# A change to a kernel

A Trainium2 kernel in Tile for eight cores. Each change is traced through the code before it is run; then its result is given, and at the end why.

## The reference

~~~python
import jax, jax.numpy as jnp
from jax import lax
import numpy as np
D_MODEL = 1024
BATCH = 1
SEQ = 1024
DEPTH = 1
CHUNK = 64
MIX_WIDTH = D_MODEL
CONV_CH = MIX_WIDTH // 2
CONV_WIDTH = 31
CONV_GROUPS = 8
HGRN_WIDTH = MIX_WIDTH - CONV_CH
HGRN_HEADS = 4
HGRN_DK = HGRN_WIDTH // HGRN_HEADS
HGRN_DV = HGRN_WIDTH // HGRN_HEADS
IN_COLS = 2 * CONV_CH + 4 * HGRN_WIDTH
D_FF = 4 * D_MODEL
RMS_EPS = 1e-6
GN_EPS = 1e-5
kernel_name = "hymba_conformer_hgrn2_adaln_block"
def _rms(x, w):
    xf = x.astype(jnp.float32)
    y = xf * lax.rsqrt(jnp.mean(xf * xf, axis=-1, keepdims=True) + RMS_EPS)
    return (y * w.astype(jnp.float32)).astype(x.dtype)
def _conv_mixer(u_val, u_gate, w_dw, b_dw, gn_gain, gn_bias):
    B, S, _ = u_val.shape
    u = u_val * jax.nn.sigmoid(u_gate)
    y = lax.conv_general_dilated(
        u, w_dw[:, None, :].astype(u.dtype), window_strides=(1,),
        padding=[(CONV_WIDTH - 1, 0)],
        dimension_numbers=("NWC", "WIO", "NWC"),
        feature_group_count=CONV_CH) + b_dw
    yf = y.astype(jnp.float32).reshape(B, S, CONV_GROUPS, CONV_CH // CONV_GROUPS)
    mu = jnp.mean(yf, axis=-1, keepdims=True)
    var = jnp.mean(jnp.square(yf - mu), axis=-1, keepdims=True)
    yf = ((yf - mu) * lax.rsqrt(var + GN_EPS)).reshape(B, S, CONV_CH)
    yf = yf * gn_gain.astype(jnp.float32) + gn_bias.astype(jnp.float32)
    return jax.nn.silu(yf).astype(u_val.dtype)
def _hgrn2(q, fl, i, g, lb, g_out):
    B, S, _ = q.shape
    N = S // CHUNK
    f32 = jnp.float32
    qf = jax.nn.silu(q.astype(f32))
    f = lb + (1.0 - lb) * jax.nn.sigmoid(fl.astype(f32))
    logf = jnp.log(f)
    k = 1.0 - f
    v = i.astype(f32)
    def to_chunks(t, d):
        return t.reshape(B, N, CHUNK, HGRN_HEADS, d).transpose(1, 0, 3, 2, 4)
    qc, kc, lc = to_chunks(qf, HGRN_DK), to_chunks(k, HGRN_DK), to_chunks(logf, HGRN_DK)
    vc = to_chunks(v, HGRN_DV)
    causal = jnp.tril(jnp.ones((CHUNK, CHUNK), dtype=bool))
    def step(state, inp):
        qb, kb, vb, lb_ = inp
        cum = jnp.cumsum(lb_, axis=2)
        diff = cum[:, :, :, None, :] - cum[:, :, None, :, :]
        decay = jnp.exp(jnp.where(causal[None, None, :, :, None], diff, -jnp.inf))
        att = jnp.einsum("bhtk,bhsk,bhtsk->bhts", qb, kb, decay)
        o = jnp.einsum("bhts,bhsv->bhtv", att, vb) + \
            jnp.einsum("bhtk,bhkv->bhtv", qb * jnp.exp(cum), state)
        last = cum[:, :, -1:, :]
        state = jnp.exp(last[:, :, 0, :])[..., None] * state + \
            jnp.einsum("bhsk,bhsv->bhkv", kb * jnp.exp(last - cum), vb)
        return state, o
    s0 = jnp.zeros((B, HGRN_HEADS, HGRN_DK, HGRN_DV), f32)
    _, oc = lax.scan(step, s0, (qc, kc, vc, lc))
    o = oc.transpose(1, 0, 3, 2, 4).reshape(B, S, HGRN_HEADS, HGRN_DV)
    o = _rms(o, g_out.reshape(HGRN_HEADS, HGRN_DV))
    o = o * jax.nn.silu(g.astype(f32).reshape(B, S, HGRN_HEADS, HGRN_DV))
    return o.reshape(B, S, HGRN_WIDTH).astype(q.dtype)
def setup_float32(seed: int = 0) -> dict:
    key = jax.random.key(0)
    ks = jax.random.split(key, 20)
    nrm = jax.random.normal
    L, D = DEPTH, D_MODEL
    return {
        "x": nrm(ks[0], (BATCH, SEQ, D), jnp.float32),
        "c": nrm(ks[1], (BATCH, D), jnp.float32),
        "w_ada": nrm(ks[2], (L, D, 6 * D), jnp.float32) * D ** -0.5,
        "b_ada": nrm(ks[3], (L, 6 * D), jnp.float32) * 0.02,
        "lb_logits": nrm(ks[4], (L + 1, HGRN_WIDTH), jnp.float32) * 0.1,
        "g_pre_mix": 1.0 + 0.02 * nrm(ks[5], (L, D), jnp.float32),
        "w_in": nrm(ks[6], (L, D, IN_COLS), jnp.float32) * D ** -0.5,
        "b_in": nrm(ks[7], (L, IN_COLS), jnp.float32) * 0.02,
        "w_dw": nrm(ks[8], (L, CONV_WIDTH, CONV_CH), jnp.float32) * CONV_WIDTH ** -0.5,
        "b_dw": nrm(ks[9], (L, CONV_CH), jnp.float32) * 0.02,
        "gn_gain": 1.0 + 0.02 * nrm(ks[10], (L, CONV_CH), jnp.float32),
        "gn_bias": nrm(ks[11], (L, CONV_CH), jnp.float32) * 0.02,
        "g_hgrn_out": 1.0 + 0.02 * nrm(ks[12], (L, HGRN_WIDTH), jnp.float32),
        "w_out": nrm(ks[13], (L, MIX_WIDTH, D), jnp.float32) * MIX_WIDTH ** -0.5,
        "g_post_mix": 1.0 + 0.02 * nrm(ks[14], (L, D), jnp.float32),
        "g_pre_ffn": 1.0 + 0.02 * nrm(ks[15], (L, D), jnp.float32),
        "w_up": nrm(ks[16], (L, D, D_FF), jnp.float32) * D ** -0.5,
        "w_down": nrm(ks[17], (L, D_FF, D), jnp.float32) * D_FF ** -0.5,
        "g_post_ffn": 1.0 + 0.02 * nrm(ks[18], (L, D), jnp.float32),
    }
def reference_float32(x, c, w_ada, b_ada, lb_logits, g_pre_mix, w_in, b_in, w_dw, b_dw, gn_gain,
              gn_bias, g_hgrn_out, w_out, g_post_mix, g_pre_ffn, w_up, w_down, g_post_ffn):
    lb_all = jnp.cumsum(jax.nn.softmax(lb_logits.astype(jnp.float32), axis=0), axis=0)
    c_act = jax.nn.silu(c)
    for l in range(DEPTH):
        mod = c_act @ w_ada[l] + b_ada[l]
        sh_m, sc_m, gt_m, sh_f, sc_f, gt_f = [m[:, None, :] for m in jnp.split(mod, 6, axis=-1)]
        h = _rms(x, g_pre_mix[l]) * (1.0 + sc_m) + sh_m
        p = h @ w_in[l] + b_in[l]
        o0 = 2 * CONV_CH
        cv = _conv_mixer(p[..., :CONV_CH], p[..., CONV_CH:o0],
                         w_dw[l], b_dw[l], gn_gain[l], gn_bias[l])
        W = HGRN_WIDTH
        hg = _hgrn2(p[..., o0:o0 + W], p[..., o0 + W:o0 + 2 * W],
                    p[..., o0 + 2 * W:o0 + 3 * W], p[..., o0 + 3 * W:o0 + 4 * W],
                    lb_all[l], g_hgrn_out[l])
        y = jnp.concatenate([cv, hg], axis=-1) @ w_out[l]
        x = x + gt_m * _rms(y, g_post_mix[l])
        h = _rms(x, g_pre_ffn[l]) * (1.0 + sc_f) + sh_f
        y = jnp.square(jax.nn.relu(h @ w_up[l])) @ w_down[l]
        x = x + gt_f * _rms(y, g_post_ffn[l])
    return x
_first_inputs = setup_float32
def setup_float32(seed=0):
    import zlib
    import numpy as np
    out = dict(_first_inputs(seed))
    spreads = {}
    factors = {'lb_logits': 8.0,
     'g_pre_mix': 4.89,
     'b_in': 4.216,
     'b_dw': 53.928,
     'gn_gain': 200.0,
     'gn_bias': 200.0,
     'g_hgrn_out': 63.8,
     'g_post_mix': 43.292,
     'g_pre_ffn': 59.916,
     'g_post_ffn': 80.921}
    for name, (base, spread) in spreads.items():
        noise = np.random.default_rng([zlib.crc32(name.encode()), seed]).standard_normal(out[name].shape)
        drawn = base * np.exp(spread * noise) if base else spread * noise
        out[name] = __import__('jax').numpy.asarray(drawn.astype(out[name].dtype))
    for name, factor in factors.items():
        out[name] = (out[name] * factor).astype(out[name].dtype)
    return out
_narrow_inputs = setup_float32
def setup_float32(seed=0):
    out = dict(_narrow_inputs(seed))
    wider = {'gn_gain': 5.5, 'gn_bias': 5.96, 'g_hgrn_out': 3.39, 'g_pre_ffn': 3.09, 'g_post_ffn': 3.58}
    for name, times in wider.items():
        mean = out[name].mean()
        out[name] = (mean + times * (out[name] - mean)).astype(out[name].dtype)
    return out
_drawn_inputs = setup_float32
def setup_float32(seed=0):
    import zlib
    import numpy as np
    out = dict(_drawn_inputs(seed))
    spreads = {}
    factors = {}
    for name, (base, spread) in spreads.items():
        noise = np.random.default_rng([zlib.crc32(name.encode()), seed]).standard_normal(out[name].shape)
        drawn = base * np.exp(spread * noise) if base else spread * noise
        out[name] = __import__('jax').numpy.asarray(drawn.astype(out[name].dtype))
    for name, factor in factors.items():
        out[name] = (out[name] * factor).astype(out[name].dtype)
    return out
def setup_inputs():
    return {k: jnp.asarray(v).astype(jnp.bfloat16) for k, v in setup_float32(0).items()}
def reference(**inputs):
    out = reference_float32(**{k: v.astype(jnp.float32) for k, v in inputs.items()})
    return jax.tree.map(lambda v: v.astype(jnp.bfloat16), out)
~~~

## The kernel

This version passes the check below. Parts that the changes do not touch are left out, as marked.

~~~python
from contextlib import ExitStack
import numpy as np
import ml_dtypes
import concourse.tile as tile
import concourse.bass as bass
from concourse import mybir
from concourse.libnrt import PhysicalAddress, get_dma_mask_from_physical, logical_to_physical_core_id
from concourse.replica_groups import get_hbm_peer
A = mybir.ActivationFunctionType
OP = mybir.AluOpType
BF = mybir.dt.bfloat16
F32 = mybir.dt.float32
U16 = mybir.dt.uint16
I32 = mybir.dt.int32
ALL = [list(range(8))]
ENG = mybir.EngineType
T = 128
H = 32
W = T + H
NB = 8
def input_shard_spec():
    every = ("core_a", "core_b", "hbm")
    return {"c": (None, every), "w_ada": (None, every, None),
            "w_up": (None, None, "hbm"), "w_down": (None, "hbm", None)}
# ... lines 25 to 35 stand in the diff
        rk[r, :, 0] = 0.0 if r == 0 else 1.0
        for j in range(8):
            rk[r, :, 1 + j] = 1.0 if j < r else 0.0
            rk[r, :, 9 + j] = 0.0 if j < r else -1e30
    rank_d = nc.inline_tensor(rk.reshape(1024, 17), name="k_rank")
    with (
        tc.sbuf_pool(name="cst", bufs=1) as cp,
# ... lines 43 to 45 left out
    ):
        def bank(name, shape=(128, 512), dt=F32):
            return psp.tile(list(shape), dt, name=name, tag="b")
        def sb(name, shape, dt=F32, tag=None):
            return cp.tile(list(shape), dt, name=name, tag=tag or name)
# ... lines 51 to 53 left out
        wa1 = sb("wa1", [128, 2048], BF)
        nc.sync.dma_start(out=wa1[:], in_=wada[:, 0:2048])
        win = ins["w_in"][0].rearrange("(k p) f -> p k f", p=128)
        COL = {"uv": 0, "ug": 512, "q": 1024, "fl": 1536, "i": 2048, "g": 2560}
# ... lines 58 to 62 left out
        mod2 = sb("mod2", [128, 8, 32])
        sall = sb("sall", [128, 8, 260], I32)
        cc1 = ctx.enter_context(tc.collective(replica_groups=ALL, shared_outs=[mod1[:], mod2[:], sall[:]], sems=3))
        wdmas = []
        SYNC = mybir.DependencyInfo(mybir.DependencyClass.Sync, mybir.DependencyReason.DATA)
        def wload(dst, src, depth=2, after=None):
            d = nc.sync.dma_start(out=dst, in_=src)
            if after is not None:
                tc.add_manual_dep(d.ins, after.ins.name, SYNC, reason="behind the exchange")
            elif len(wdmas) >= depth:
# ... lines 73 to 79 stand in the diff
        xh = sb("xh", [H, 1024], BF)
        nc.sync.dma_start(out=xh[:], in_=ins["x"][0, bass.ds((pid * 128 + 992) % 1024, H), :])
        def load_in(nm, after=None):
            t = wp.tile([128, 8, 512], BF, name="w_" + nm, tag="w")
            wload(t[:], win[:, :, COL[nm]:COL[nm] + 512], after=after)
            wt[nm] = t
        wout = ins["w_out"][0].rearrange("(k p) f -> p k f", p=128)
# ... lines 87 to 90 left out
        def pload(name, items, eng):
            t = sb(name, [128, 128], BF)
            at, rows = 0, {}
            for nm, ap in items:
                n = ap.shape[0]
                eng.dma_start(out=t[at:at + n, :], in_=ap)
                rows[nm] = (at, at + n)
                at += n
            return t, rows, at
        def pr(nm):
            return ins[nm].rearrange("o (k p) -> (o k) p", p=128)
        wdw = sb("wdw", [31, 512], BF)
        nc.gpsimd.dma_start(out=wdw[:], in_=ins["w_dw"][0])
        pack1, rows1, np1 = pload("pack1", (("b_ada", pr("b_ada")), ("g_pre_mix", pr("g_pre_mix")),
                                            ("lb", pr("lb_logits"))), nc.gpsimd)
        brow = sb("brow", [1, 3584], BF)
        nc.gpsimd.dma_start(out=brow[0:1, 0:3072], in_=ins["b_in"][:, :])
        nc.gpsimd.dma_start(out=brow[0:1, 3072:3584], in_=ins["b_dw"][:, :])
# ... lines 109 to 114 stand in the diff
        nc.vector.memset(omat[:], 1.0 / 128)
        onesm = sb("onesm", [128, 128], BF)
        nc.vector.memset(onesm[:], 1.0)
# ... lines 118 to 124 left out
        kp = sb("kp", [128, NB, 8, 64], BF, tag="kp8")
        nc.vector.memset(kp[:].rearrange("p i c t -> p (i c t)").bitcast(F32), 0.0)
# ... lines 127 to 130 left out
        cps = bank("cps", [128, 1])
        nc.tensor.matmul(cps[:], crow[0:1, :], ones_row[0:1, 0:1], start=True, stop=True)
        ce = sb("ce", [128, 1])
        nc.scalar.activation(ce[:], cps[:], A.Exp, scale=-1.0)
        nc.vector.tensor_scalar(ce[:], ce[:], 1.0, None, op0=OP.add)
# ... lines 136 to 138 left out
        def matvec(w, n, name):
            mp = bank(name, [128, n])
            for f in range(n):
                nc.tensor.matmul(mp[:, f:f + 1], w[:, f * 128:(f + 1) * 128], csil[:], start=True, stop=True)
            ms = sb(name + "_s", [128, n])
            return ms, nc.vector.tensor_copy(ms[:], mp[:])
        m1, m1i = matvec(wa1, 16, "m1")
        def gather(dst, src, i):
            cc1.remote_dma_broadcast_einops(dst[:], src[:], remote_sem=cc1.sems[i], repeat="R p f -> S p R f")
            cc1.wait_inc(cc1.sems[i], 16, acquire=[dst[:]])
        gather(mod1, m1, 0)
        pack2, rows2, np2 = pload("pack2", tuple((nm, pr(nm)) for nm in (
# ... lines 151 to 157 stand in the diff
        ups, dns, wo = [], [], []
        def load_up(j):
            t = wp.tile([128, 8, 512], BF, name=f"up{j}", tag="w")
            wload(t[:], wup[:, :, j * 512:(j + 1) * 512])
            ups.append(t)
        def load_dn(j):
            t = wp.tile([128, 4, 1024], BF, name=f"dn{j}", tag="w")
            wload(t[:], wdn[j])
            dns.append(t)
        def rstd(ssq, n, inv, eps, name):
            t = sb(name, [128, 1])
            nc.scalar.activation(t[0:n], ssq[0:n], A.Ln, bias=eps[0:n], scale=inv)
            nc.scalar.activation(t[0:n], t[0:n], A.Exp, scale=-0.5)
            return t
        junk = sb("junk", [128, 1024], BF)
        junk3 = sb("junk3", [H, 1024], BF, tag="cum")
        ssx = sb("ssx", [128, 2])
        ssh = sb("ssh", [128, 2])
        def ttr(out, a, acc):
            nc.vector.tensor_tensor_reduce(out, a, a, 1.0, 0.0, OP.mult, OP.add, acc)
        KO = (0, 4, 1, 5, 2, 6, 3, 7)
        def ttr2(a, b, acc):
            nc.vector.tensor_tensor_reduce(junk4[:], a, b, 1.0, 0.0, OP.mult, OP.add, acc)
# ... lines 181 to 187 stand in the diff
        nc.vector.tensor_tensor(ssx[:, 0:1], ssx[:, 0:1], ssx[:, 1:2], op=OP.add)
        ttr(junk3[:, 512:1024], xh[:, 512:1024], ssh[0:H, 1:2])
        rsx = rstd(ssx[:, 0:1], 128, 1.0 / 1024, eps6, "rsx")
        nc.vector.tensor_tensor(ssh[0:H, 0:1], ssh[0:H, 0:1], ssh[0:H, 1:2], op=OP.add)
        dgx = sb("dgx", [128, 128], BF)
        nc.vector.tensor_scalar(dgx[:], ident, rsx[:, 0:1], None, op0=OP.mult)
        rsh = rstd(ssh[:, 0:1], H, 1.0 / 1024, eps6, "rsh")
        dgh = sb("dgh", [H, H], BF)
        nc.vector.tensor_scalar(dgh[:], ident[0:H, 0:H], rsh[0:H, 0:1], None, op0=OP.mult)
        par = {}
        def unpack(pk, rows, n):
            pps = bank("pps", [128, n], BF)
            nc.tensor.transpose(pps[:], pk[0:n, :], ident[0:n, 0:n])
            pt = sb(f"par{n}", [128, n])
            nc.vector.tensor_copy(pt[:], pps[:])
            for nm, (x0, x1_) in rows.items():
                par[nm] = pt[:, x0:x1_]
        def P(nm, i=None):
            return par[nm] if i is None else par[nm][:, i:i + 1]
        unpack(pack1, rows1, np1)
        wdp = bank("wdp", [128, 4, 32], BF)
        for c in range(4):
            nc.tensor.transpose(wdp[:, c, 0:31], wdw[:, c * 128:(c + 1) * 128], ident[0:31, 0:31])
# ... lines 211 to 213 left out
        def build_wd(eng, c):
            for j0 in range(0, 31, 8):
                n = min(8, 31 - j0)
                if eng is nc.gpsimd:
                    eng.affine_select(out=wd[:, c, j0:j0 + n], in_=wdT16[:, c, j0:j0 + n, None].to_broadcast([128, n, 128]),
                                      compare_op=OP.is_equal, fill=0.0, base=0, pattern=[[0, n], [-1, 128]],
                                      channel_multiplier=1)
                else:
                    eng.tensor_tensor(wd[:, c, j0:j0 + n], ident[:, None, :].to_broadcast([128, n, 128]),
                                      wdT16[:, c, j0:j0 + n, None].to_broadcast([128, n, 128]), op=OP.mult)
# ... lines 224 to 230 stand in the diff
        xhp = bank("xhp", [128, 8, H])
        for k in range(8):
            nc.tensor.matmul(xhp[:, k, :], xh[:, k * 128:(k + 1) * 128], dgh[:], start=True, stop=True)
        hT = sb("hT", [128, 8, W], BF)
        def modulate():
            bsh, bsc = P("b_ada")[:, 0:8], P("b_ada")[:, 8:16]
            modv = sb("modv", [128, 16])
            nc.vector.tensor_reduce(modv[:], mod1[:].rearrange("p r f -> p f r"), mybir.AxisListType.X, OP.add)
            am = sb("am", [128, 8])
            bm = sb("bm", [128, 8])
            nc.vector.scalar_tensor_tensor(am[:], modv[:, 8:16], 1.0, bsc, op0=OP.add, op1=OP.add)
            nc.vector.tensor_tensor(am[:], am[:], P("g_pre_mix"), op=OP.mult)
            nc.vector.tensor_tensor(bm[:], modv[:, 0:8], bsh, op=OP.add)
            hh = sb("hh", [128, 8, H], F32, tag="yd0")
            nc.vector.tensor_tensor(hh[:], xhp[:], am[:, :, None].to_broadcast([128, 8, H]), op=OP.mult)
            nc.vector.tensor_tensor(hT[:, :, 0:H], hh[:], bm[:, :, None].to_broadcast([128, 8, H]), op=OP.add)
            for k in range(4):
                nc.vector.tensor_scalar(hT[:, k, H:W], xps[0][:, k, :], am[:, k:k + 1], bm[:, k:k + 1],
                                        op0=OP.mult, op1=OP.add)
            for k in range(4, 8):
                nc.scalar.activation(hT[:, k, H:W], xps[1][:, k - 4, :], A.Identity, bias=bm[:, k:k + 1],
                                     scale=am[:, k:k + 1])
        gps = [bank(f"gps{i}", [128, 2, W]) for i in range(2)]
        vps = [bank(f"vps{i}", [128, 2, W]) for i in range(2)]
        def bias_cm(nm, c, out, n, first):
            o = COL[nm] + c * 128
            nc.tensor.matmul(out, brow[0:1, o:o + 128], ones_row[0:1, 0:n], start=first, stop=False,
                             skip_group_check=True)
        def proj_cm(nm, c, out, n):
            for k in range(8):
                nc.tensor.matmul(out, wt[nm][:, k, c * 128:(c + 1) * 128], hT[:, k, W - n:W],
                                 start=False, stop=(k == 7), skip_group_check=True)
        for c in range(4):
# ... lines 264 to 283 stand in the diff
        ue = [sb("ue0", [128, 2, W], F32, tag="xh"), sb("ue1", [128, 2, W])]
        u = sb("u", [128, 4, W], BF)
        fps = [bank(f"fps{i}", [128, 2, T]) for i in range(2)]
        for c in range(4):
            bias_cm("fl", c, fps[c // 2][:, c % 2, :], T, c % 2 == 0)
# ... lines 289 to 296 stand in the diff
            if c % 2:
                i = c // 2
                nc.vector.tensor_tensor(u[:, 2 * i:2 * i + 2, :], vps[i][:], ue[i][:], op=OP.mult)
                nc.vector.tensor_scalar(u[:, 2 * i:2 * i + 2, 0:H], u[:, 2 * i:2 * i + 2, 0:H], rkt[:, 0:1], None,
                                        op0=OP.mult)
        fe = sb("fe", [128, 4, T], F32, tag="fe")
# ... lines 303 to 329 stand in the diff
                             start=(c % 2 == 0), stop=False, skip_group_check=True)
        def conv(c, js=range(31)):
# ... lines 332 to 399 stand in the diff
        yb, yd, ysq, yr, mps, vrs = ({} for _ in range(6))
# ... lines 401 to 416 stand in the diff
                             start=True, stop=True)
        def gn_rs(i):
# ... lines 419 to 481 stand in the diff
        nc.vector.tensor_tensor(lm[:], ldec.rearrange("p j h -> p h j"),
                                rkt[:, None, 1:9].to_broadcast([128, 4, 8]), op=OP.mult)
        for h in range(4):
            nc.vector.tensor_tensor_scan(lp[:, h, :], ones8[:], lm[:, h, :], 0.0, OP.mult, OP.add)
# ... lines 486 to 491 stand in the diff
            sj = sall[:, j, 0:256].bitcast(BF).rearrange("p (h v) -> p h v", h=4)
            if eng is nc.scalar:
                for h in range(4):
                    nc.scalar.activation(gj[:, h, :], sj[:, h, :], A.Copy, scale=lm[:, h, j:j + 1])
            else:
                eng.tensor_tensor(gj[:], sj, lm[:, :, j:j + 1].to_broadcast([128, 4, 128]), op=OP.mult)
# ... lines 498 to 506 stand in the diff
            for c in range(2):
                for i in range(NB):
                    t0 = c * 64 + 8 * i
# ... lines 510 to 552 stand in the diff
                                    compare_op=OP.is_equal, fill=0.0, base=0, pattern=[[0, 8], [-1, 128]],
                                    channel_multiplier=1)
            return dg
        def gate_rows(dg, name, tag):
            out = sb(name, [128, 1024], F32, tag=tag)
            for c in range(2):
                gp = bank(f"{name}_p{c}")
                nc.tensor.matmul(gp[:], onesm[:], dg[:, 4 * c:4 * c + 4, :].rearrange("p k f -> p (k f)"),
# ... lines 561 to 566 stand in the diff
        for i in range(2):
            for h in (2 * i, 2 * i + 1):
                nc.tensor.matmul(ops_[i][:, h % 2, :], v[:, h * 128:(h + 1) * 128], attS[:, h, :],
                                 start=(h % 2 == 0), stop=False, skip_group_check=True)
            for j in range(7):
                for h in (2 * i, 2 * i + 1):
                    nc.tensor.matmul(ops_[i][:, h % 2, :], gjt[j][:, h, :], qx[:, h, :], start=False, stop=(j == 6),
                                     skip_group_check=True)
            nc.scalar.activation(osq[:, hv[i], :], ops_[i][:], A.Square)
        for h in range(4):
            nc.vector.scalar_tensor_tensor(ge[:, h, :], ggp[:, h, :], P("g_hgrn_out", h), ge[:, h, :],
                                           op0=OP.mult, op1=OP.mult)
        y1 = [bank(f"y1{c}") for c in range(2)]
        hgT = sb("hgT", [128, 4, T], BF, tag="ab")
        def yproj(c, ks):
            for k in ks:
                src = cvT[:, k, :] if k < 4 else hgT[:, k - 4, :]
                nc.tensor.matmul(y1[c][:], src, wo[c][:, k, :], start=(k == 0), stop=(k == 7))
        yproj(0, range(2))
        oms = [bank(f"oms{i}", [128, 2, T]) for i in range(2)]
        orr = sb("orr", [128, 4, T], F32, tag="fr1")
        og = sb("og", [128, 4, T], F32, tag="lf")
        for i in range(2):
            nc.tensor.matmul(oms[i][:].rearrange("p c t -> p (c t)"), omat[:],
                             osq[:, hv[i], :].rearrange("p c t -> p (c t)"), start=True, stop=True)
            nc.scalar.activation(orr[:, hv[i], :], oms[i][:], A.Ln, bias=eps6[:])
            nc.scalar.activation(orr[:, hv[i], :], orr[:, hv[i], :], A.Exp, scale=-0.5)
            nc.vector.tensor_tensor(og[:, hv[i], :], ops_[i][:], ge[:, hv[i], :], op=OP.mult)
        for i in range(2):
            nc.vector.tensor_tensor(hgT[:, hv[i], :], og[:, hv[i], :], orr[:, hv[i], :], op=OP.mult)
# ... lines 597 to 604 left out
        tmp = sb("tmp", [128, 1024], BF, tag="cum")
        junk4 = sb("junk4", [128, 512], BF, tag="d2")
        dgt = gate_diag(1, "gtf")
        gtfp = [bank(f"gtf_p{c}") for c in range(2)]
# ... lines 609 to 613 left out
        nc.scalar.activation(junk[:, half[0]], y1[0][:], A.Square, accum_out=s2[:, 0:1])
        nc.scalar.activation(junk[:, half[0]], tmp[:, half[0]], A.Square, accum_out=s2[:, 2:3])
        ttr2(tmp[:, half[0]], xt[:, half[0]], s2[:, 4:5])
        nc.vector.tensor_tensor(tmp[:, half[1]], y1[1][:], gtm[:, half[1]], op=OP.mult)
        nc.scalar.activation(junk[:, half[1]], y1[1][:], A.Square, accum_out=s2[:, 1:2])
        nc.vector.tensor_scalar(s2[:, 0:1], s2[:, 0:1], 1.0 / 1024, 1e-6, op0=OP.mult, op1=OP.add)
        ttr2(tmp[:, half[1]], xt[:, half[1]], s2[:, 5:6])
        rm = sb("rm", [128, 1])
        nc.scalar.activation(rm[:], s2[:, 1:2], A.Ln, bias=s2[:, 0:1], scale=1.0 / 1024)
        nc.scalar.activation(rm[:], rm[:], A.Exp, scale=-0.5)
        ttr2(tmp[:, half[1]], tmp[:, half[1]], s2[:, 3:4])
        nc.vector.tensor_scalar(s2[:, 4:5], s2[:, 4:5], s2[:, 5:6], 2.0, op0=OP.add, op1=OP.mult)
        nc.vector.tensor_tensor(s2[:, 2:3], s2[:, 2:3], s2[:, 3:4], op=OP.add)
        nc.vector.scalar_tensor_tensor(s2[:, 6:7], s2[:, 2:3], rm[:, 0:1], s2[:, 4:5], op0=OP.mult, op1=OP.add)
        nc.vector.scalar_tensor_tensor(s2[:, 6:7], s2[:, 6:7], rm[:, 0:1], ssx[:, 0:1], op0=OP.mult, op1=OP.add)
# ... lines 629 to 632 left out
        nc.vector.tensor_scalar(dgf[:], ident, rf[:, 0:1], None, op0=OP.mult)
        nc.vector.tensor_scalar(dgr[:], ident, rf[:, 0:1], rm[:, 0:1], op0=OP.mult, op1=OP.mult)
        hps = [bank(f"hps{g}", [128, 4, T]) for g in range(2)]
        for n, (src, dg) in enumerate(((xt, dgf), (tmp, dgr))):
            for k in KO:
                nc.tensor.matmul(hps[k // 4][:, k % 4, :], src[:, k * 128:(k + 1) * 128], dg[:],
                                 start=(n == 0 and k % 4 == 0), stop=(n == 1), skip_group_check=True)
# ... lines 640 to 642 left out
        for k in range(4):
            nc.vector.tensor_scalar(h2[:, k, :], hps[0][:, k, :], af[:, k:k + 1], bfv[:, k:k + 1],
                                    op0=OP.mult, op1=OP.add)
            h2i = nc.scalar.activation(h2[:, k + 4, :], hps[1][:, k, :], A.Identity, bias=bfv[:, k + 4:k + 5],
                                       scale=af[:, k + 4:k + 5])
        gtf = sb("gtf", [128, 1024], F32, tag="wa1")
        for c in range(2):
            nc.scalar.activation(gtf[:, half[c]], gtfp[c][:], A.Copy)
        nc.gpsimd.tensor_tensor(x1[:], tmp[:], rm[:, 0:1].to_broadcast([128, 1024]), op=OP.mult)
        nc.gpsimd.tensor_tensor(x1[:], x1[:], xt[:], op=OP.add)
        h2p = sb("h2p", [128, 8, T], BF, tag="qe")
        yrecv = sb("yrecv", [128, 1024], BF, tag="dd")
# ... lines 655 to 670 left out
        def up(j, src, hid, name):
            p = bank(f"{name}{j}", [128, 4, T])
            for k in KO:
                for i in range(4):
                    nc.tensor.matmul(p[:, i, :], ups[j][:, k, i * 128:(i + 1) * 128], src[:, k, :],
                                     start=(k == 0 and i == 0), stop=(k == 7), skip_group_check=True)
            rl = cp.tile([128, 4, T], F32, name=f"rl{name}{j}", tag="kdif", bufs=3)
            nc.vector.tensor_scalar(rl[:], p[:], 0.0, None, op0=OP.max)
            nc.scalar.activation(hid[:, 4 * j:4 * j + 4, :], rl[:], A.Square)
# ... lines 680 to 685 left out
        yp = [bank(f"yp{c}") for c in range(2)]
        ysend = sb("ysend", [128, 1024], BF, tag="d2")
# ... lines 688 to 696 left out
        y2 = [bank(f"y2{c}") for c in range(2)]
        tmp2 = sb("tmp2", [128, 1024], F32, tag="gtm")
        for c in range(2):
# ... lines 700 to 702 left out
            nc.tensor.matmul(y2[c][:], ident, yrecv[:, half[c]], start=False, stop=True)
            nc.scalar.activation(junk[:, half[c]], y2[c][:], A.Square, accum_out=s2[:, 4 + c:5 + c])
            if c == 1:
                nc.vector.tensor_tensor(s2[:, 4:5], s2[:, 4:5], s2[:, 5:6], op=OP.add)
            nc.vector.tensor_tensor(tmp2[:, half[c]], y2[c][:], gtf[:, half[c]], op=OP.mult)
        ro = rstd(s2[:, 4:5], 128, 1.0 / 1024, eps6, "ro")
        ob = sb("ob", [128, 2, 512], BF, tag="fe")
        for c in range(2):
            nc.vector.scalar_tensor_tensor(ob[:, c, :], tmp2[:, half[c]], ro[:, 0:1], x1[:, half[c]],
                                           op0=OP.mult, op1=OP.add)
# ... lines 713 to 728 left out
~~~

## The check

Each version is built for the chip and then run in the instruction-level simulator with its race detector on. The run must end, and the outputs must be finite and agree with the reference within bounds. A version can fail by a data race, a semaphore race, a deadlock, NaN or inf, wrong values, a read of memory that it has not written, or a refusal by the build. The simulator fills memory that was never written with NaN and refuses most reads of bytes that still belong to an earlier tile. Tile gives a tile its slot at its first write; tiles of one tag take their slots in the order in which the code first writes them, while other ready work may be reordered; a deadlock over slots is found when the kernel is built.

## Change 1, to the kernel above

~~~diff
--- before.py
+++ after.py
@@ -25,11 +25,12 @@
 def kernel(tc, ins, outs):
     nc = tc.nc
     bfnp = ml_dtypes.bfloat16
-    consts = np.zeros((128, 384), np.float32)
+    consts = np.zeros((128, 512), np.float32)
     consts[:, 0:128] = np.eye(128)
     consts[0:64, 128:192] = 1.0 / 64
     consts[64:128, 192:256] = 1.0 / 64
     consts[:, 256:384] = (np.arange(128)[None, :] >= np.arange(128)[:, None])
+    consts[:, 384:512] = consts[:, 0:128] - consts[:, 128:256]
     const_d = nc.inline_tensor(consts.astype(bfnp), name="k_consts")
     rk = np.zeros((8, 128, 17), np.float32)
     for r in range(8):
@@ -73,7 +74,7 @@
                 tc.add_manual_dep(d.ins, wdmas[-depth].ins.name, SYNC, reason="bounded weight stream")
             wdmas.append(d)
             return d
-        cst = sb("cst", [128, 384], BF)
+        cst = sb("cst", [128, 512], BF)
         nc.scalar.dma_start(out=cst[:], in_=const_d[:, :])
         xt = sb("xt", [128, 1024], BF)
         nc.sync.dma_start(out=xt[:], in_=ins["x"][0, bass.ds(pid * 128, 128), :])
@@ -109,6 +110,7 @@
         ident = cst[:, 0:128]
         gmat = cst[:, 128:256]
         cmask = cst[:, 256:384].bitcast(U16)
+        cmat = cst[:, 384:512]
         ones_row = sb("ones_row", [1, W], BF)
         nc.vector.memset(ones_row[:], 1.0)
         omat = sb("omat", [128, 128], BF)
@@ -151,7 +153,7 @@
             "g_pre_ffn", "g_post_mix", "g_post_ffn", "gn_gain", "gn_bias", "g_hgrn_out")), nc.gpsimd)
         wload(wt["ug"][:, :, 0:256], win[:, :, COL["ug"]:COL["ug"] + 256], after=csil_i)
         wload(wt["ug"][:, :, 256:512], win[:, :, COL["ug"] + 256:COL["ug"] + 512], after=m1i)
-        for nm in ("uv", "fl", "i", "q", "g"):
+        for nm in ("uv", "fl", "i", "q"):
             load_in(nm)
         wa2 = wp.tile([128, 4096], BF, name="wa2", tag="w")
         wload(wa2[:], wada[:, 2048:6144])
@@ -181,7 +183,7 @@
         def warm(n):
             wps = bank("warm")
             for _ in range(n):
-                nc.tensor.matmul(wps[:, 0:384], ident, cst[:], start=True, stop=True, skip_group_check=True)
+                nc.tensor.matmul(wps[:, 0:384], ident, cst[:, 0:384], start=True, stop=True, skip_group_check=True)
         nc.scalar.activation(junk[:, 0:512], xt[:, 0:512], A.Square, accum_out=ssx[:, 0:1])
         ttr(junk[:, 512:1024], xt[:, 512:1024], ssx[:, 1:2])
         nc.scalar.activation(junk3[:, 0:512], xh[:, 0:512], A.Square, accum_out=ssh[0:H, 0:1])
@@ -224,7 +226,6 @@
         build_wd(nc.gpsimd, 0)
         build_wd(nc.gpsimd, 1)
         build_wd(nc.gpsimd, 2)
-        build_wd(nc.gpsimd, 3)
         xps = [bank(f"xps{g}", [128, 4, T]) for g in range(2)]
         for k in range(8):
             nc.tensor.matmul(xps[k // 4][:, k % 4, :], xt[:, k * 128:(k + 1) * 128], dgx[:], start=True, stop=True)
@@ -264,20 +265,25 @@
             bias_cm("ug", c, gps[c // 2][:, c % 2, :], W, c % 2 == 0)
             bias_cm("uv", c, vps[c // 2][:, c % 2, :], W, c % 2 == 0)
         modulate()
+        build_wd(nc.vector, 3)
         lbm = sb("lbm", [128, 4])
         nc.vector.tensor_tensor(lbm[:], P("lb")[:, 0:4], P("lb")[:, 4:8], op=OP.max)
         lbe = sb("lbe", [128, 2, 4])
         nc.vector.tensor_tensor(lbe[:, 0, :], P("lb")[:, 0:4], lbm[:], op=OP.subtract)
         nc.vector.tensor_tensor(lbe[:, 1, :], P("lb")[:, 4:8], lbm[:], op=OP.subtract)
+        lbl = sb("lbl", [128, 4])
+        nc.vector.tensor_copy(lbl[:], lbe[:, 1, :])
         nc.scalar.activation(lbe[:], lbe[:], A.Exp)
         nc.vector.tensor_tensor(lbm[:], lbe[:, 0, :], lbe[:, 1, :], op=OP.add)
+        lom = sb("lom", [128, 4])
+        nc.scalar.activation(lom[:], lbm[:], A.Ln)
         nc.vector.reciprocal(lbm[:], lbm[:])
         lb = sb("lb", [128, 4])
-        oml = sb("oml", [128, 4])
         nc.vector.tensor_tensor(lb[:], lbe[:, 0, :], lbm[:], op=OP.mult)
-        nc.vector.tensor_tensor(oml[:], lbe[:, 1, :], lbm[:], op=OP.mult)
-        def clampv(e, c):
-            nc.vector.tensor_scalar(e, e, c, None, op0=OP.min)
+        nc.vector.tensor_tensor(lom[:], lbl[:], lom[:], op=OP.subtract)
+        def negexp(e, z):
+            nc.vector.tensor_scalar(e, z, -40.0, None, op0=OP.max)
+            nc.scalar.activation(e, e, A.Exp, scale=-1.0)
         def lnexp(e):
             nc.scalar.activation(e, e, A.Ln, bias=1.0)
             nc.scalar.activation(e, e, A.Exp, scale=-1.0)
@@ -289,8 +295,7 @@
         for c in range(4):
             proj_cm("ug", c, gps[c // 2][:, c % 2, :], W)
             if c % 2:
-                nc.scalar.activation(ue[c // 2][:], gps[c // 2][:], A.Exp, scale=-1.0)
-                clampv(ue[c // 2][:], 1e18)
+                negexp(ue[c // 2][:], gps[c // 2][:])
                 lnexp(ue[c // 2][:])
         for c in range(4):
             proj_cm("uv", c, vps[c // 2][:, c % 2, :], W)
@@ -303,27 +308,35 @@
         lf = sb("lf", [128, 4, T], F32, tag="lf")
         fr1 = sb("fr1", [128, 4, T], F32, tag="fr1")
         cum = sb("cum", [128, 4, T])
-        kk = sb("kk", [128, 4, T], BF)
+        ck = sb("ck", [128, 4, T], F32, tag="wa1")
         kdec = sb("kdec", [128, 4, T], BF)
+        cl = sb("cl", [128, 4])
         hv = [slice(0, 2), slice(2, 4)]
-        def fl_exp(i):
-            nc.scalar.activation(fe[:, hv[i], :], fps[i][:], A.Exp, scale=-1.0)
-            clampv(fe[:, hv[i], :], 5e8)
+        def fl_max(i):
+            nc.vector.tensor_scalar(ck[:, hv[i], :], fps[i][:], -20.0, None, op0=OP.max)
         def fl_log(i):
+            nc.scalar.activation(fe[:, hv[i], :], ck[:, hv[i], :], A.Exp, scale=-1.0)
             for h in (2 * i, 2 * i + 1):
                 nc.scalar.activation(lf[:, h, :], fe[:, h, :], A.Ln, bias=1.0, scale=lb[:, h:h + 1])
             nc.scalar.activation(fr1[:, hv[i], :], fe[:, hv[i], :], A.Ln, bias=1.0)
+        def fl_cum(i):
             nc.vector.tensor_tensor(lf[:, hv[i], :], lf[:, hv[i], :], fr1[:, hv[i], :], op=OP.subtract)
-        def fl_cum(i):
+            nc.gpsimd.tensor_tensor(ck[:, hv[i], :], ck[:, hv[i], :], fr1[:, hv[i], :], op=OP.add)
             nc.vector.tensor_tensor_scan(cum[:, hv[i], :].rearrange("p h t -> p (h t)"),
                                          rmask[:, hv[i], :].rearrange("p h t -> p (h t)"),
                                          lf[:, hv[i], :].rearrange("p h t -> p (h t)"), 0.0, OP.mult, OP.add)
+            nc.vector.tensor_tensor(cl[:, hv[i]], cum[:, hv[i], T - 1], lom[:, hv[i]], op=OP.add)
+            nc.vector.tensor_tensor(ck[:, hv[i], :], ck[:, hv[i], :], cum[:, hv[i], :], op=OP.add)
+        def fl_dec(i):
+            for h in (2 * i, 2 * i + 1):
+                nc.scalar.activation(kdec[:, h, :], ck[:, h, :], A.Exp, scale=-1.0, bias=cl[:, h:h + 1])
         for c in range(4):
             proj_cm("fl", c, fps[c // 2][:, c % 2, :], T)
-        fl_exp(0)
+        fl_max(0)
         fl_log(0)
-        fl_exp(1)
+        fl_max(1)
         fl_log(1)
+        fl_cum(0)
         yps = [bank(f"yps{i}", [128, 2, T]) for i in range(2)]
         for c in range(4):
             nc.tensor.matmul(yps[c // 2][:, c % 2, :], brow[0:1, 3072 + c * 128:3200 + c * 128], ones_row[0:1, 0:T],
@@ -332,68 +345,61 @@
             for j in js:
                 nc.tensor.matmul(yps[c // 2][:, c % 2, :], wd[:, c, j, :], u[:, c, 2 + j:2 + j + T], start=False,
                                  stop=(j == 30), skip_group_check=True)
-        conv(0)
         ips = bank("ips", [128, 512])
         nc.tensor.matmul(ips[:], ones_row[0:1, 0:T], brow[0:1, COL["i"]:COL["i"] + 512], start=True, stop=False)
         for k in range(8):
             nc.tensor.matmul(ips[:], hT[:, k, H:W], wt["i"][:, k, :], start=False, stop=(k == 7))
-        fl_cum(0)
-        fl_cum(1)
-        for i in range(2):
-            nc.scalar.activation(fr1[:, hv[i], :], fr1[:, hv[i], :], A.Exp, scale=-1.0)
-            for h in (2 * i, 2 * i + 1):
-                nc.vector.scalar_tensor_tensor(kk[:, h, :], fe[:, h, :], oml[:, h:h + 1], fr1[:, h, :],
-                                               op0=OP.mult, op1=OP.mult)
-            for h in (2 * i, 2 * i + 1):
-                nc.scalar.activation(kdec[:, h, :], cum[:, h, :], A.Exp, scale=-1.0, bias=cum[:, h, T - 1:T])
-            nc.vector.tensor_tensor(kdec[:, hv[i], :], kdec[:, hv[i], :], kk[:, hv[i], :], op=OP.mult)
-        spk = sb("spk", [128, 260], I32)
-        nc.vector.tensor_copy(spk[:, 256:260].bitcast(F32), cum[:, :, T - 1])
         v = sb("v", [128, 512], BF)
         nc.scalar.activation(v[:], ips[:], A.Copy)
+        fl_dec(0)
+        fl_cum(1)
+        fl_dec(1)
+        spk = sb("spk", [128, 260], I32)
+        nc.gpsimd.tensor_copy(spk[:, 256:260].bitcast(F32), cum[:, :, T - 1])
+        conv(0)
+        conv(1, range(0, 7))
         kdp = bank("kdp", [128, 4, 128], BF)
+        kdT = sb("kdT", [128, 4, 128], BF)
         for h in range(4):
             nc.tensor.transpose(kdp[:, h, :], kdec[:, h, :], ident)
-        kdT = sb("kdT", [128, 4, 128], BF)
         nc.vector.tensor_copy(kdT[:], kdp[:])
-        conv(1, range(0, 14))
+        conv(1, range(7, 14))
         unpack(pack2, rows2, np2)
         sps = bank("sps", [128, 4, 128])
         for h in range(4):
             nc.tensor.matmul(sps[:, h, :], kdT[:, h, :], v[:, h * 128:(h + 1) * 128], start=True, stop=True)
         conv(1, range(14, 31))
-        cumc = cum[:].rearrange("p h (c t) -> p (h c) t", c=2)
+        ckc = ck[:].rearrange("p h (c t) -> p (h c) t", c=2)
         cumb = cum[:].rearrange("p h (n b) -> p (h n) b", b=8)
-        kkc = kk[:].rearrange("p h (c t) -> p (h c) t", c=2)
+        cr = sb("cr", [128, 4, 16])
+        crc = cr[:].rearrange("p h (c i) -> p (h c) i", c=2)
+        nc.vector.tensor_tensor(cr[:], cum[:].rearrange("p h (n b) -> p h n b", b=8)[:, :, :, 3],
+                                lom[:, :, None].to_broadcast([128, 4, 16]), op=OP.add)
+        cm = sb("cm", [128, 4])
+        nc.vector.tensor_tensor(cm[:], cum[:, :, 63], lom[:], op=OP.add)
         kd_ = {}
         def kdif(i):
             n = 8 * (i + 1)
             kd_[i] = cp.tile([128, 8, 64], F32, name=f"kdif{i}", tag="kdif", bufs=3)
-            nc.gpsimd.tensor_tensor(kd_[i][:, :, 0:n], cumc[:, :, 8 * i + 3:8 * i + 4].to_broadcast([128, 8, n]),
-                                    cumc[:, :, 0:n], op=OP.subtract)
+            nc.gpsimd.tensor_tensor(kd_[i][:, :, 0:n], crc[:, :, i:i + 1].to_broadcast([128, 8, n]),
+                                    ckc[:, :, 0:n], op=OP.subtract)
         def kexp(i):
             n = 8 * (i + 1)
             nc.scalar.activation(kp[:, i, :, 0:n], kd_[i][:, :, 0:n], A.Exp)
-        def kmul(i):
-            n = 8 * (i + 1)
-            nc.vector.tensor_tensor(kp[:, i, :, 0:n], kp[:, i, :, 0:n], kkc[:, :, 0:n], op=OP.mult)
         d2 = sb("d2", [128, 64, 8])
         dd = sb("dd", [128, 4, T])
         nc.vector.tensor_tensor(d2[:], cumb, cumb[:, :, 3:4].to_broadcast([128, 64, 8]), op=OP.subtract)
+        for i in range(4):
+            kdif(i)
         for i in range(3):
-            kdif(i)
             kexp(i)
-            kmul(i)
-        kdif(3)
-        kexp(3)
-        kmul(3)
         kdif(4)
-        kdif(5)
         spk_i = nc.scalar.activation(spk[:, 0:256].bitcast(BF), sps[:].rearrange("p h v -> p (h v)"), A.Copy)
         gather(sall, spk, 1)
+        load_in("g", after=spk_i)
         for c in range(2):
             t = wp.tile([128, 8, 512], BF, name=f"wo{c}", tag="w")
-            wload(t[:], wout[:, :, c * 512:(c + 1) * 512], after=spk_i if c == 0 else None)
+            wload(t[:], wout[:, :, c * 512:(c + 1) * 512])
             wo.append(t)
         load_up(0)
         cvT = sb("cvT", [128, 4, T], BF, tag="kdT")
@@ -401,16 +407,13 @@
         def gn_copy(i):
             yb[i] = sb(f"yb{i}", [128, 2, T], BF)
             nc.scalar.activation(yb[i][:], yps[i][:], A.Copy)
-        def gn_mean(i):
+        def gn_center(i):
             mps[i] = bank(f"mps{i}", [128, 2, T])
-            nc.tensor.matmul(mps[i][:].rearrange("p c t -> p (c t)"), gmat, yb[i][:].rearrange("p c t -> p (c t)"),
+            nc.tensor.matmul(mps[i][:].rearrange("p c t -> p (c t)"), cmat, yb[i][:].rearrange("p c t -> p (c t)"),
                              start=True, stop=True)
-        def gn_sub(i):
-            yd[i] = sb(f"yd{i}", [128, 2, T], F32, tag=f"yd{i}")
-            nc.vector.tensor_tensor(yd[i][:], yb[i][:], mps[i][:], op=OP.subtract)
         def gn_sq(i):
             ysq[i] = sb(f"ysq{i}", [128, 2, T], BF)
-            nc.scalar.activation(ysq[i][:], yd[i][:], A.Square)
+            nc.scalar.activation(ysq[i][:], mps[i][:], A.Square)
         def gn_var(i):
             vrs[i] = bank(f"vrs{i}", [128, 2, T])
             nc.tensor.matmul(vrs[i][:].rearrange("p c t -> p (c t)"), gmat, ysq[i][:].rearrange("p c t -> p (c t)"),
@@ -419,63 +422,66 @@
             yr[i] = sb(f"yr{i}", [128, 2, T])
             nc.scalar.activation(yr[i][:], vrs[i][:], A.Ln, bias=eps5[:])
             nc.scalar.activation(yr[i][:], yr[i][:], A.Exp, scale=-0.5)
-        def gn_aff(i):
-            nc.vector.tensor_tensor(yd[i][:], yd[i][:], yr[i][:], op=OP.mult)
+        def gn_gain(i):
+            yd[i] = sb(f"yd{i}", [128, 2, T], F32, tag=f"yd{i}")
             for c in range(2):
-                nc.vector.tensor_scalar(yd[i][:, c, :], yd[i][:, c, :], P("gn_gain", 2 * i + c),
-                                        P("gn_bias", 2 * i + c), op0=OP.mult, op1=OP.add)
-            nc.vector.tensor_scalar(yr[i][:], yd[i][:], -40.0, None, op0=OP.max)
+                nc.vector.scalar_tensor_tensor(yd[i][:, c, :], mps[i][:, c, :], P("gn_gain", 2 * i + c), yr[i][:, c, :],
+                                               op0=OP.mult, op1=OP.mult)
+            for c in range(2):
+                nc.vector.tensor_scalar(yr[i][:, c, :], yd[i][:, c, :], P("gn_bias", 2 * i + c), -40.0,
+                                        op0=OP.add, op1=OP.max)
         def gn_silu(i):
             nc.scalar.activation(yr[i][:], yr[i][:], A.Exp, scale=-1.0)
             lnexp(yr[i][:])
         def gn_out(i):
-            nc.vector.tensor_tensor(cvT[:, 2 * i:2 * i + 2, :], yd[i][:], yr[i][:], op=OP.mult)
+            for c in range(2):
+                nc.vector.scalar_tensor_tensor(cvT[:, 2 * i + c, :], yd[i][:, c, :], P("gn_bias", 2 * i + c),
+                                               yr[i][:, c, :], op0=OP.add, op1=OP.mult)
         qe = sb("qe", [128, 4, T], F32, tag="qe")
         qf = sb("qf", [128, 4, T], BF)
         qx = sb("qx", [128, 4, T], BF)
         ab = sb("ab", [128, 4, T], BF)
         q2 = sb("q2", [128, 4, T], BF)
+        m2, _ = matvec(wa2, 32, "m2")
         qps = bank("qps", [128, 4, T])
         for c in range(4):
             bias_cm("q", c, qps[:, c, :], T, c == 0)
+        kexp(3)
+        gn_copy(0)
         kexp(4)
-        kmul(4)
-        gn_copy(0)
+        kdif(5)
         kdif(6)
+        gather(mod2, m2, 2)
+        kdif(7)
+        nc.gpsimd.tensor_tensor(dd[:, :, 64:128], cum[:, :, 64:128], cum[:, :, 63:64].to_broadcast([128, 4, 64]),
+                                op=OP.subtract)
+        nc.gpsimd.tensor_tensor(dd[:, :, 0:64], cm[:, :, None].to_broadcast([128, 4, 64]), ck[:, :, 0:64],
+                                op=OP.subtract)
+        for c in range(2):
+            proj_cm("q", c, qps[:, c, :], T)
+        gn_center(0)
+        gn_sq(0)
         kexp(5)
-        kmul(5)
-        kdif(7)
-        nc.gpsimd.tensor_tensor(dd[:], cum[:], cum[:, :, 63:64].to_broadcast([128, 4, T]), op=OP.subtract)
-        nc.scalar.activation(q2[:].rearrange("p h t -> p (h t)"), d2[:].rearrange("p n b -> p (n b)"), A.Exp)
-        nc.scalar.activation(qx[:], cum[:], A.Exp)
-        for c in range(2):
-            proj_cm("q", c, qps[:, c, :], T)
-        gn_mean(0)
-        gn_sub(0)
-        gn_sq(0)
-        kexp(6)
-        kmul(6)
         for c in range(2, 4):
             proj_cm("q", c, qps[:, c, :], T)
         gn_var(0)
-        m2, _ = matvec(wa2, 32, "m2")
-        nc.scalar.activation(qe[:], qps[:], A.Exp, scale=-1.0)
-        clampv(qe[:], 1e18)
+        negexp(qe[:], qps[:])
         gn_rs(0)
         lnexp(qe[:])
-        gather(mod2, m2, 2)
-        gn_aff(0)
+        gn_gain(0)
+        nc.scalar.activation(q2[:].rearrange("p h t -> p (h t)"), d2[:].rearrange("p n b -> p (n b)"), A.Exp)
+        kexp(6)
         kexp(7)
+        nc.scalar.activation(ab[:, :, 64:128], dd[:, :, 64:128], A.Exp)
+        nc.scalar.activation(ab[:, :, 0:64], dd[:, :, 0:64], A.Exp)
         nc.vector.tensor_tensor(qf[:], qps[:], qe[:], op=OP.mult)
         nc.vector.tensor_tensor(q2[:], q2[:], qf[:], op=OP.mult)
-        nc.scalar.activation(ab[:, :, 0:64], dd[:, :, 0:64], A.Exp, scale=-1.0)
-        nc.scalar.activation(ab[:, :, 64:128], dd[:, :, 64:128], A.Exp)
-        kmul(7)
-        nc.vector.tensor_tensor(ab[:, :, 0:64], ab[:, :, 0:64], kk[:, :, 0:64], op=OP.mult)
         nc.vector.tensor_tensor(ab[:, :, 64:128], ab[:, :, 64:128], qf[:, :, 64:128], op=OP.mult)
-        nc.vector.tensor_tensor(qx[:], qx[:], qf[:], op=OP.mult)
+        nc.scalar.activation(qx[:], cum[:], A.Exp)
         conv(2)
         conv(3)
+        gn_copy(1)
+        gn_silu(0)
         ldec = sall[:, :, 256:260].bitcast(F32)
         lm = sb("lm", [128, 4, 8])
         lp = sb("lp", [128, 4, 8])
@@ -486,6 +492,8 @@
         nc.vector.tensor_tensor(lm[:], lp[:, :, 7:8].to_broadcast([128, 4, 8]), lp[:], op=OP.subtract)
         nc.vector.tensor_tensor(lm[:], lm[:], rkt[:, None, 9:17].to_broadcast([128, 4, 8]), op=OP.add)
         nc.scalar.activation(lm[:], lm[:], A.Exp)
+        nc.vector.tensor_tensor(qx[:], qx[:], qf[:], op=OP.mult)
+        gn_out(0)
         gjt = {}
         def gscale(j, eng):
             gj = gjt[j] = cp.tile([128, 4, 128], BF, name=f"gj{j}", tag="gj", bufs=7)
@@ -498,9 +506,6 @@
         gscale(1, nc.gpsimd)
         gscale(3, nc.gpsimd)
         gscale(5, nc.gpsimd)
-        gn_silu(0)
-        gn_out(0)
-        gn_copy(1)
         gscale(0, nc.vector)
         aps_ = bank("aps", [128, 4, T])
         for h in range(4):
@@ -510,43 +515,42 @@
                     nc.tensor.matmul(aps_[c * 64:c * 64 + 64, h, t0:t0 + 8], kp[:, i, h * 2 + c, :],
                                      q2[:, h, t0:t0 + 8], start=True, stop=True)
             nc.tensor.matmul(aps_[0:64, h, 64:128], ab[:, h, 0:64], ab[:, h, 64:128], start=True, stop=True)
-        gn_mean(1)
-        gn_sub(1)
+        gn_center(1)
         gn_sq(1)
-        gscale(6, nc.scalar)
-        ggp = bank("ggp", [128, 4, T])
-        for c in range(4):
-            bias_cm("g", c, ggp[:, c, :], T, c == 0)
-        for c in range(2):
-            proj_cm("g", c, ggp[:, c, :], T)
         nc.vector.copy_predicated(attS[0:64], cmask[0:64, None, :].to_broadcast([64, 4, T]), aps_[0:64])
         nc.vector.copy_predicated(attS[64:128, :, 64:128], cmask[64:128, None, 64:128].to_broadcast([64, 4, 64]),
                                   aps_[64:128, :, 64:128])
+        ggp = bank("ggp", [128, 4, T])
+        for c in range(4):
+            bias_cm("g", c, ggp[:, c, :], T, c == 0)
+        for c in range(2):
+            proj_cm("g", c, ggp[:, c, :], T)
         gn_var(1)
         for c in range(2, 4):
             proj_cm("g", c, ggp[:, c, :], T)
+        gn_rs(1)
         gscale(2, nc.vector)
-        gn_rs(1)
-        gn_aff(1)
+        gn_gain(1)
         gscale(4, nc.vector)
+        gscale(6, nc.scalar)
+        gn_silu(1)
         ge = sb("ge", [128, 4, T], F32, tag="fe")
-        nc.scalar.activation(ge[:], ggp[:], A.Exp, scale=-1.0)
-        clampv(ge[:], 1e18)
-        gn_silu(1)
+        negexp(ge[:], ggp[:])
         lnexp(ge[:])
         gn_out(1)
         mod2v = sb("mod2v", [128, 32])
-        nc.vector.tensor_reduce(mod2v[:], mod2[:].rearrange("p r f -> p f r"), mybir.AxisListType.X, OP.add)
         mb = sb("mb", [128, 32])
-        nc.vector.tensor_tensor(mb[:], mod2v[:], P("b_ada")[:, 16:48], op=OP.add)
         ggs = sb("ggs", [128, 16])
-        nc.vector.tensor_tensor(ggs[:, 0:8], mb[:, 0:8], P("g_post_mix"), op=OP.mult)
-        nc.vector.tensor_tensor(ggs[:, 8:16], mb[:, 24:32], P("g_post_ffn"), op=OP.mult)
         gsb = sb("gsb", [128, 16], BF)
-        nc.vector.tensor_copy(gsb[:], ggs[:])
         af = sb("af", [128, 8])
-        nc.vector.scalar_tensor_tensor(af[:], mb[:, 16:24], 1.0, P("g_pre_ffn"), op0=OP.add, op1=OP.mult)
         bfv = mb[:, 8:16]
+        def modvec():
+            nc.vector.tensor_reduce(mod2v[:], mod2[:].rearrange("p r f -> p f r"), mybir.AxisListType.X, OP.add)
+            nc.vector.tensor_tensor(mb[:], mod2v[:], P("b_ada")[:, 16:48], op=OP.add)
+            nc.vector.tensor_tensor(ggs[:, 0:8], mb[:, 0:8], P("g_post_mix"), op=OP.mult)
+            nc.vector.tensor_tensor(ggs[:, 8:16], mb[:, 24:32], P("g_post_ffn"), op=OP.mult)
+            nc.vector.tensor_copy(gsb[:], ggs[:])
+            nc.vector.scalar_tensor_tensor(af[:], mb[:, 16:24], 1.0, P("g_pre_ffn"), op0=OP.add, op1=OP.mult)
         def gate_diag(i, name):
             dg = sb(name + "_d", [128, 8, 128], BF, tag="dg")
             nc.gpsimd.affine_select(out=dg[:], in_=gsb[:, 8 * i:8 * i + 8, None].to_broadcast([128, 8, 128]),
@@ -561,6 +565,7 @@
                                  start=True, stop=True)
                 nc.scalar.activation(out[:, c * 512:(c + 1) * 512], gp[:], A.Copy)
             return out
+        modvec()
         dgm = gate_diag(0, "gtm")
         ops_ = [bank(f"ops{i}", [128, 2, T]) for i in range(2)]
         osq = sb("osq", [128, 4, T], BF, tag="kdec")
~~~

### Trace

1. The hunks, in order.
 - `consts`/`cst` grow to 512 columns; `cmat` is columns 384:512; `warm` reads 0:384.
 - "g" leaves the early loads and is loaded `after=spk_i`; `wo0` loses that edge (tag "w").
 - Conv weight slice 3 moves from GpSimd to VectorE, after `modulate()`.
 - `lbl`, `lom` replace `oml`; `negexp` replaces `clampv`.
 - `ck` (tag "wa1"), `cl` replace `kk`; `fl_max`, `fl_cum`, `fl_dec` are rewritten.
 - `spk` decay copy goes to GpSimd; convs are reordered around `kdp`.
 - `cr` feeds `kdif` and `cm` feeds `dd`; `kmul` goes; four `kdif` calls precede three `kexp` (tag "kdif", 3 slots).
 - Group norm: `gn_center`, `gn_gain`, new `gn_out`; `mps` lives longer.
 - `m2` and its gather (semaphore 2) move earlier; `dd`, `ab` are reformed; `gn_silu`, `gscale`, `modvec` move.

2. Constants. `consts[:, 0:128] - consts[:, 128:256]` stands after both are filled. Its diagonal is 63/64 and its in-group entries are -1/64, both exact in bf16. It is symmetric, so using it as `lhsT` gives y minus its group mean. DMA shapes are [128, 512] on both sides, and `warm` has 384 columns on both sides.

3. Weight stream. The order of first writes is ug, uv, fl, i, q, wa2, g, wo0, wo1, up0. Could g's wait hold back something `spk_i` needs? `spk_i` needs `sps`, hence `kdT`, `v` and the fl and i projections; their loads are ahead of g. wa2 is ahead of g too, so `m2` does not wait on it. With depth 2, wo0 waits on wa2, wo1 on g, up0 on wo0: all earlier. `wt["g"]` is set before `proj_cm("g")` is traced. The slot count is in a left-out line. No cycle appears.

4. Vector `build_wd(nc.vector, 3)` writes `wd[:, 3]` from `ident` and `wdT16`, both SBUF and both starting at partition 0. `conv(3)` is later. Multiplying by the identity gives the same diagonal as `affine_select`.

5. Lower bound. `lbl` copies logit 1 less the max before the exponent overwrites `lbe`. `lom = Ln(lbm)` reads the sum before `reciprocal` replaces it; Tile orders that write after the read. Then `lom = lbl - lom`, the log of softmax entry 1, which is log(1 - lb). The sign is right.

6. Gate algebra. With e = exp(-z), k = (1-lb)·e/(1+e), so log k = lom - (z + ln(1+e)). `ck` holds max(z, -20), then GpSimd adds `fr1`, then VectorE adds `cum`. Hence lom - ck = log k - cum. `cl` is `cum[:, h, 127] + lom`, and `kdec = Exp(-ck + cl)` is k·exp(last - cum). exp(20) is about 4.85e8, close to the old clamp 5e8. `fl_log` reads `ck` for `fe` before the adds, and the write-after-read is tracked. `ck` itself reads PSUM only through VectorE; the GpSimd add has both operands in SBUF, which satisfies the Trainium skill's PSUM rule that GpSimd cannot touch PSUM.

7. Tag "wa1": wa1 is 4096 bytes, `ck` 4·128·4 = 2048, `gtf` 4096. wa1's last read is the m1 matvec, before `fl_max`. `ck`'s last readers are `kdif(7)` and the lower half of `dd`; `gtf` is written far later. Closed.

8. Block keys. `cr[:, h, n] = cum[:, h, 8n+3] + lom`, shape [128,4,16]. `crc` maps n = 8c + i to row 2h + c. For i = 0, n is 8 columns and the reference is token 3 of each chunk; i = 3 covers 32 columns with reference 27; i = 7 covers 64 with reference 59. The difference is log k + cum_ref - cum_s, matching the removed exponent times `kk`. Columns past n keep the memset zero.

9. Does `kdif(3)` deadlock, since it is traced before `kexp(0)` with three slots? Its slot is the one of `kdif0`, whose only reader is `kexp(0)` on ScalarE. `kexp(0)` needs `kdif0` and `kp`, not `kdif(3)` nor any later GpSimd work. ScalarE holds nothing ahead of it that needs `kdif(3)`. GpSimd stalls briefly and the slot comes free. Then `kdif(4)` needs `kexp(1)`, `kdif(5)` needs `kexp(2)`, 6 needs `kexp(3)`, 7 needs `kexp(4)`; all are traced earlier. Closed.

10. Does the earlier gather of mod2 block? It sits between `kdif(6)` and `kdif(7)`. `m2` comes from wa2 and `csil` alone, and nothing ahead of its send reads `mod2`, so every core can send it before waiting on the others' mod2. It uses `cc1.sems[2]`, distinct from index 1 of `sall`, and one increment set of 16. `modvec` reads `mod2` after the acquiring wait. No core's send depends on another's mod2.

11. `dd` and `ab`. Upper half: cum - cum[63], exponent, times `qf`. Lower half: `cm - ck` = log k + cum[63] - cum, exponent positive scale. This equals the old `Exp(-dd)*kk`. Both halves of `dd` are written before either is read. `qx` is multiplied by `qf` later, still before `ops_`.

12. `negexp`: exp(40) is 2.35e17, finite; Ln then Exp(-) gives the sigmoid. Its z is the only PSUM input.

13. Group norm. `mps` is read by ScalarE's Square, then by `scalar_tensor_tensor` with SBUF `yr`: one PSUM tensor input, legal by the Trainium skill's PSUM page. `yd` = centred·gain·rstd; both c slices are done before `yr` is overwritten by max(yd + bias, -40). `gn_out` adds the bias again and multiplies. Correct, and `unpack(pack2)` precedes it. Same-bank accesses within `mps` are serialised by Tile.

14. PSUM banks. Around the scores the live set is at most yps1, qps, mps0, vrs0, aps, mps1, ggp, vrs1: eight, and mps0, vrs0, qps end with work traced before aps. Each holder is freed by work that needs no bank beyond these eight. yps1 ends at `gn_copy(1)`, after `conv(3)`. Nothing circular.

15. Remaining tags. cvT on "kdT" follows the `sps` matmuls; ge on "fe" follows `fr1`'s Ln; `yd0` follows `hh`. Space: +256 for cst, +256 for cr and a few small tiles, against `kk`'s 1024 removed. `spk` columns 256:260 are written by GpSimd before the gather.

16. Forecast: no fault survives. The riskiest new access is `kdif(3)` before `kexp(0)`, closed by `kexp(0)` reading only `kdif0`. The hidden lines leave a small residue; a pass is expected.

Verdict before the run: it passes the check (chance of passing: 88 in 100).

### Result

The version passed the check.

## Why change 1 passed

A near version produced NaN or inf:

~~~text
concourse.bass_interp.WorkerFailure: Worker process crashed during simulation: 1 (exit code 1), 2 (exit code 1), 3 (exit code 1), 4 (exit code 1), 5 (exit code 1), 6 (exit code 1), 7 (exit code 1), 8 (exit code 1)
Worker 1 raised bass_rust.NonfiniteError: dt.float32@yd0_701_set:[[256, 128], [1, 128]]_acted has 5287 nonfinite elements, 32.269287109375%
(The other workers' errors are in this exception's `raised`, and on stderr.)
~~~

From that version to this one (the hunks that bear on the fault; 4 others are left out):

~~~diff
--- before.py
+++ after.py
@@ -428,9 +428,9 @@
                 nc.vector.scalar_tensor_tensor(yd[i][:, c, :], mps[i][:, c, :], P("gn_gain", 2 * i + c), yr[i][:, c, :],
                                                op0=OP.mult, op1=OP.mult)
+            for c in range(2):
+                nc.vector.tensor_scalar(yr[i][:, c, :], yd[i][:, c, :], P("gn_bias", 2 * i + c), -40.0,
+                                        op0=OP.add, op1=OP.max)
         def gn_silu(i):
-            for c in range(2):
-                nc.scalar.activation(yr[i][:, c, :], yd[i][:, c, :], A.Exp, scale=-1.0,
-                                     bias=gnb[:, 2 * i + c:2 * i + c + 1])
-            clampv(yr[i][:], 1e18)
+            nc.scalar.activation(yr[i][:], yr[i][:], A.Exp, scale=-1.0)
             lnexp(yr[i][:])
         def gn_out(i):
@@ -438,6 +438,4 @@
                 nc.vector.scalar_tensor_tensor(cvT[:, 2 * i + c, :], yd[i][:, c, :], P("gn_bias", 2 * i + c),
                                                yr[i][:, c, :], op0=OP.add, op1=OP.mult)
-        gnb = sb("gnb", [128, 4])
-        nc.vector.tensor_scalar(gnb[:], P("gn_bias"), -1.0, None, op0=OP.mult)
         qe = sb("qe", [128, 4, T], F32, tag="qe")
         qf = sb("qf", [128, 4, T], BF)
~~~

The easiest break is the range of the group-norm gate's exponential. `setup_float32` scales `gn_gain` and `gn_bias` by 200 and widens them, so `yd` plus bias goes far below -88.7, where fp32 `Exp` of the negated value overflows.

In the near version `gn_silu` fed `yd[i][:, c, :]` straight to `A.Exp` with `scale=-1.0` and the `gnb` bias. It limited the result with `clampv(yr[i][:], 1e18)` only afterwards. The message names `yd0`, 128 rows of stride 256 with 128 columns, which matches one `c` slice of that activation. It counts 5287 nonfinite of 16384, or 32.27 percent. The checker stops at the value itself, before the clamp.

Here `gn_gain` first writes `yr` as `yd` plus bias, floored at -40.0 with `op1=OP.max`. `gn_silu` then exponentiates that, so the largest value is exp(40), about 2.35e17, and `lnexp` stays finite. `gn_out` adds the bias to the unclamped `yd`, so only the gate is floored.

The original kernel had the same protection in `gn_aff`, a `max` with -40.0 into `yr`. The deciding rule, that an inf on the way fails even if clamped later, comes from the check and the message. The near version on a chip: not run.

The trace in hindsight. The forecast was right. Steps 12 and 13 came nearest to the decisive place. Step 12 bounds `negexp` by exp(40), 2.35e17, and step 13 names "max(yd + bias, -40)". Step 13 did not ask what that floor prevents, and step 16 ranked `kdif(3)` as the riskiest access instead.

Steps 3, 4 and 14 rest on left-out lines: the slots of tag "w", the making of `wdT16`, and the number of PSUM slots. The pass settles those doubts for the build and the simulator, and the `kdif` slot order as well.

To carry over. When a change moves an exponential or its limit, check that the argument is floored before the `Exp`, with the input scales of the test; a clamp on the result comes after the inf that the check reports.
